# A change to a kernel

A Trainium2 kernel in Tile. Each change is traced through the code before it is run; then its result is given, and at the end why.

## The inputs

From the reference program:

~~~python
D_MODEL = 1024
BATCH = 1
SEQ = 512
DEPTH = 2
GRID_W = 64
CTX_LEN = 256
N_MOD = 9
D_FF = 2816
DEEPNORM_ALPHA = (2.0 * DEPTH) ** 0.25
DEEPNORM_BETA = (8.0 * DEPTH) ** -0.25
LN_EPS = 1e-6
GLA_HEADS = 4
GLA_DK = 32
GLA_DV = 64
GLA_GATE_RANK = 16
GLA_GATE_TAU = 16.0
GLA_CHUNK = 64
GLA_W = GLA_HEADS * GLA_DV
SWA_Q_HEADS = 8
SWA_KV_HEADS = 2
SWA_HEAD_DIM = 64
SWA_WINDOW = 128
SWA_BLOCK = 128
SWA_W = SWA_Q_HEADS * SWA_HEAD_DIM
ROPE_BASE = 10000.0
RWKV_HEADS = 4
RWKV_N = 64
RWKV_DECAY_RANK = 64
RWKV_A_RANK = 64
RWKV_GATE_RANK = 128
RWKV_GN_EPS = 64e-5
RWKV_W = RWKV_HEADS * RWKV_N
RWKV_SIZES = (RWKV_W, RWKV_W, RWKV_W, RWKV_DECAY_RANK, RWKV_DECAY_RANK,
              RWKV_A_RANK, RWKV_A_RANK, RWKV_GATE_RANK)
RWKV_IN = 3 * RWKV_W + 2 * RWKV_DECAY_RANK + 2 * RWKV_A_RANK + RWKV_GATE_RANK
D_IN = (2 * GLA_HEADS * GLA_DK + 2 * GLA_W + 2 * GLA_GATE_RANK
        + SWA_W + 2 * SWA_KV_HEADS * SWA_HEAD_DIM + RWKV_IN)
~~~

The reference program's inputs, by name, type and shape:

~~~text
x: float32 [1, 512, 1024]
c: float32 [1, 1024]
ctx: float32 [1, 256, 1024]
c_ctx: float32 [1024]
w_ada: float32 [2, 1024, 9216]
b_ada: float32 [2, 9216]
ffn1_wg: float32 [2, 1024, 2816]
ffn1_wu: float32 [2, 1024, 2816]
ffn1_wd: float32 [2, 2816, 1024]
ffn2_wg: float32 [2, 1024, 2816]
ffn2_wu: float32 [2, 1024, 2816]
ffn2_wd: float32 [2, 2816, 1024]
ln_g: float32 [2, 3, 1024]
ln_b: float32 [2, 3, 1024]
w_in: float32 [2, 1024, 2720]
w_out: float32 [2, 1024, 1024]
gla_gate_up: float32 [2, 2, 16, 128]
gla_gate_bias: float32 [2, 2, 128]
gla_norm_g: float32 [2, 256]
swa_sink: float32 [2, 8]
rwkv_mu: float32 [2, 1152]
rwkv_w0: float32 [2, 2, 256]
rwkv_w_up: float32 [2, 2, 64, 256]
rwkv_a0: float32 [2, 2, 256]
rwkv_a_up: float32 [2, 2, 64, 256]
rwkv_g_up: float32 [2, 128, 256]
rwkv_k_k: float32 [2, 256]
rwkv_k_a: float32 [2, 256]
rwkv_r_k: float32 [2, 4, 64]
rwkv_gn_g: float32 [2, 256]
rwkv_gn_b: float32 [2, 256]
~~~

## The kernel

This version passes the check below. Parts that the changes do not touch are left out, as marked.

~~~python
import math
from contextlib import ExitStack
import numpy as np
import concourse.bass as bass
import concourse.tile as tile
from concourse import mybir
F32 = mybir.dt.float32
BF16 = mybir.dt.bfloat16
F32R = mybir.dt.float32r
U32 = mybir.dt.uint32
AF = mybir.ActivationFunctionType
ALU = mybir.AluOpType
PSUM = bass.MemoryType.PSUM
DRAM = bass.MemoryType.DRAM
P = 128
D = 1024
KT = D // P
NX = 512
NC = 256
NT = NX + NC
DEPTH = 2
DFF = 2816
FT = DFF // P
GROUPS = (0, 4, 8, 12, 16, 19, 22)
GMAX = 5
NMOD = 9
ALPHA = (2.0 * DEPTH) ** 0.25
LN_EPS = 1e-6
GN_EPS = 64e-5
C0 = math.exp(-0.5)
TAU = 16.0
NEG = -1.0e30
V_BADA = 0
V_LNG = 72
V_LNB = 96
V_GB = 120
V_NG = 122
V_MU = 124
V_W0 = 133
V_A0 = 137
V_KK = 141
V_KA = 143
V_RK = 145
V_GG = 147
V_GNB = 149
V_SINK = 151
NV = 159
T_RW = 0
T_GQ = 9
T_GK = 10
T_GV = 11
T_GG = 13
T_SQ = 15
T_SK = 19
T_SV = 20
class Stream:
    def __init__(self, name, idx, n, side):
        self.name, self.idx, self.n, self.side = name, idx, n, side
        self.nb, self.nch, self.nseg = n // P, n // 32, n // 256
        self.alpha = None
X = Stream("x", 0, NX, "left")
C = Stream("c", 1, NC, "right")
def _consts():
# ... lines 64 to 104 left out
    c["i16"] = np.tile(np.eye(16, dtype=f)[None], (P, 1, 1))
# ... lines 106 to 143 left out
CONSTS = _consts()
class K:
    def __init__(self, ctx, tc, ins, out):
        self.ctx, self.tc, self.nc, self.ins, self.out = ctx, tc, tc.nc, ins, out
    def pool(self, es, name, side=None, bufs=1):
        return es.enter_context(self.tc.tile_pool(name=name, bufs=bufs, side=side))
    def setup(self):
        tc, nc, ctx = self.tc, self.nc, self.ctx
        self.cp = self.pool(ctx, "cp")
        self.wpool = {"m": (self.pool(ctx, "wm"), 2, 2)}
        self.stp = self.pool(ctx, "stp")
        self.open_psum(1, 3, 1)
        self.dp = ctx.enter_context(tc.tile_pool(name="dp", bufs=1, space=DRAM))
        X.up = self.pool(ctx, "upx")
        self.ces = ExitStack()
        C.up = self.pool(self.ces, "upc", "right")
        cc = self.cp.tile([P, KT, 2], F32, name="cc")
        nc.scalar.dma_start(cc, self.ins["cc"])
        self.sc = self.cp.tile([P, KT, 38], F32, name="sc")
        nc.vector.memset(self.sc, 0.0)
# ... lines 164 to 167 left out
        for l in range(DEPTH):
            v = self.cp.tile([P, NV], F32, name=f"vec{l}")
            nc.scalar.dma_start(v, self.ins["vec"][l])
            self.vec.append(v)
            self.ms.append([self.cp.tile([P, KT, 2], F32, name=f"ms{l}_{i}") for i in range(NMOD)])
            d = self.cp.tile([P, 34], F32, name=f"dv{l}")
# ... lines 174 to 179 left out
            nc.vector.tensor_scalar(d[:, 20:22], v[:, V_GB:V_GB + 2], -1.0, None, ALU.mult)
            self.dv.append(d)
        with ExitStack() as es:
            self.load_consts(self.pool(es, "tmp"), ("ones_s",))
            self.ones_r = self.cp.tile([P, P], F32R, name="ones_r")
            self.nc.scalar.activation(self.ones_r, self.c["ones_s"], AF.Copy)
        self.load_consts(self.cp, ("ident", "idp", "ones_m", "b64", "hm", "hs", "hq"))
        self.eps = self.cp.tile([P, 2], F32, name="eps")
        nc.vector.memset(self.eps[:, 0:1], LN_EPS)
        nc.vector.memset(self.eps[:, 1:2], GN_EPS)
        self.nsplit = 0
        self.nada, self.tail, self.pre = 8, None, {}
        self.wnames = []
        self.im1 = {s.name: [self.dp.tile([16, 4160], F32, name=f"im1{s.name}{i}") for i in range(2)] for s in (X, C)}
        self.im2 = {s.name: [self.dp.tile([16, 4160], F32, name=f"im2{s.name}{i}") for i in range(2)] for s in (X, C)}
        self.nbatch = 0
        self.rsd = [self.dp.tile([P, NX], F32, name=f"rsd{l}") for l in range(DEPTH)]
        self.spill = {(s.name, l): self.dp.tile([P, KT, s.n], F32, name=f"spill{s.name}{l}")
                      for s in (X, C) for l in range(DEPTH)}
    def load_consts(self, pool, names):
        for n in names:
            t = pool.tile(list(CONSTS[n].shape), F32, name=f"c_{n}")
            self.nc.scalar.dma_start(t, self.ins[f"c_{n}"])
            self.c[n] = t
    def open_psum(self, ln, mm, mi):
        self.pes = ExitStack()
        self.nbank = {"ln": ln, "mm": mm, "mi": mi}
        self.pm = self.psum_pool(self.pes, f"pm{mm}")
    def psum_pool(self, es, name):
        return es.enter_context(self.tc.tile_pool(name=name, bufs=1, space=PSUM))
    def pln(self, name):
        return self.pm.tile([P, 512], F32, name=name, tag="ln", bufs=self.nbank["ln"])
    def pmm(self, name):
        return self.pm.tile([P, 512], F32, name=name, tag="mm", bufs=self.nbank["mm"])
    def weights(self, es, s, raw, n):
        self.wpool["f"] = (self.pool(es, f"wf{s.name}{len(self.wnames)}", s.side), raw, n)
        self.wnames.append(0)
    def work_pool(self, es, s, name):
        pool = self.pool(es, name, s.side)
        self.load_consts(pool, ("eg",))
        s.eg = self.c["eg"]
        return pool
    def dump(self, name, t, n):
        pass
    def mark(self, name):
        pass
    def ada_chunk(self, l, ch):
# ... lines 227 to 231 left out
        ps = self.ada_ps
        for qt in range(4):
            w = self.wpool["f"][0].tile([P, 2, 256], F32, name=f"wa{l}_{ch}_{qt}", tag="wada", bufs=self.nada)
            nc.sync.dma_start(w, self.ins["ada"][l, ch, qt])
            for x in range(2):
                k = 2 * qt + x
                g = k % 4
                nc.tensor.matmul(ps[32 * g:32 * g + 32, :256], self.sc[:, k, 6 - 2 * cc:38 - 2 * cc], w[:, x, :],
                                 start=cc == 0 and k < 4, stop=cc == 3 and k >= 4)
        if cc < 3:
            return
        r = self.wpool["f"][0].tile([P, 2, 256], F32, name=f"adr{l}_{i}", tag="wada", bufs=self.nada)[:, 0]
        nc.vector.tensor_copy(r, ps[:, :256])
        def tail():
            for j in range(2):
                nc.tensor.matmul(ps[:, 256 + 8 * j:264 + 8 * j], r[:, j * P:(j + 1) * P], self.c["sel"],
                                 start=True, stop=True)
            b = self.vec[l][:, V_BADA + 8 * i:V_BADA + 8 * i + 8].rearrange("p (a j) -> p a j", j=2)
            nc.vector.tensor_tensor(self.ms[l][i].rearrange("p (a j) s -> p a j s", j=2),
                                    ps[:, 256:272].rearrange("p (j a s) -> p a j s", j=2, s=2),
                                    b.unsqueeze(3).to_broadcast([P, 4, 2, 2]), ALU.add)
        self.tail = tail
    def ada_tail(self):
        if self.tail is not None:
            t, self.tail = self.tail, None
            t()
    def ada_some(self, n):
        self.credit += n
        while self.credit >= 1 and self.pending:
            self.credit -= 1
            self.ada_chunk(*self.pending.pop(0))
    def ada_need(self, l, i):
        while any(x[0] < l or (x[0] == l and x[1] // 4 <= i) for x in self.pending):
            self.ada_chunk(*self.pending.pop(0))
        while self.pending and self.pending[0][1] % 4:
            self.ada_chunk(*self.pending.pop(0))
        self.ada_tail()
    def load_split(self, ap, k0, n, name, lane):
        nc = self.nc
        wp, nr, nw = self.wpool[lane]
        raw = wp.tile([P, 4, P], F32, name=f"r_{name}", tag="raw", bufs=nr)
        nc.sync.dma_start(raw[:, :n], ap[:, k0:k0 + n])
        hi = wp.tile([P, 4, P], F32R, name=f"h_{name}", tag="whi", bufs=nw)
        lo = wp.tile([P, 4, P], F32R, name=f"l_{name}", tag="wlo", bufs=nw)
        nc.scalar.activation(hi[:, :n], raw[:, :n], AF.Copy)
        self.nsplit += 1
        e = nc.vector if self.nsplit % 2 else nc.gpsimd
        e.tensor_tensor(lo[:, :n], raw[:, :n], hi[:, :n].bitcast(F32), ALU.subtract)
        return hi, lo
    def step(self, n):
        return 4 if n % 4 == 0 or n > 6 else (n + 1) // 2 if n > 4 else n
    def prefetch(self, ap, n, name, lane):
        step = self.step(n)
        for k0 in range(0, n, step):
            self.pre[name, k0] = self.load_split(ap, k0, min(step, n - k0), f"{name}_{k0}", lane)
    def products(self, outs, mh, ml, n, N, lane="f"):
        step = self.step(n)
        for k0 in range(0, n, step):
            w = min(step, n - k0)
            ws = [self.pre.pop((name, k0), None) or self.load_split(ap, k0, w, f"{name}_{k0}", lane) for _, ap, name in outs]
            for k in range(w):
                kk = k0 + k
                for (ps, _, _), (hi, lo) in zip(outs, ws):
                    for a, (wt, mv) in enumerate(((hi, mh), (lo, mh), (hi, ml))):
                        self.nc.tensor.matmul(ps[:, :N], wt[:, k, :], mv[kk][:, :N],
                                              start=kk == 0 and a == 0, stop=kk == n - 1 and a == 2)
    def product(self, ps, ap, mh, ml, n, N, name, lane="f"):
        nc = self.nc
        step = self.step(n)
        for k0 in range(0, n, step):
            w = min(step, n - k0)
            hi, lo = self.pre.pop((name, k0), None) or self.load_split(ap, k0, w, f"{name}_{k0}", lane)
            for k in range(w):
                for a, (wt, mv) in enumerate(((hi, mh), (hi, ml), (lo, mh))):
                    kk = k0 + k
                    nc.tensor.matmul(ps[:, :N], wt[:, k, :], mv[kk][:, :N],
                                     start=kk == 0 and a == 0, stop=kk == n - 1 and a == 2)
    def split(self, hi, lo, src):
        self.nc.scalar.activation(hi, src, AF.Copy)
        self.nc.gpsimd.tensor_tensor(lo, src, hi.bitcast(F32), ALU.subtract)
    def new_u(self, s, nm):
        s.uh = [s.up.tile([P, s.n], F32R, name=f"uh{s.name}{k}_{nm}", tag=f"uh{k}") for k in range(KT)]
        s.ul = [s.up.tile([P, s.n], F32R, name=f"ul{s.name}{k}_{nm}", tag=f"ul{k}") for k in range(KT)]
    def mod_vectors(self, s, l, i, ln):
        nc = self.nc
        nm = f"{s.name}{l}_{i}"
        sh, sc = self.ms[l][3 * i][:, :, s.idx], self.ms[l][3 * i + 1][:, :, s.idx]
        A = self.cp.tile([P, KT], F32, name=f"A{nm}", tag="mvA", bufs=3)
        B = self.cp.tile([P, KT], F32, name=f"B{nm}", tag="mvB", bufs=3)
# ... lines 321 to 331 left out
    def gate_vector(self, s, l, i):
        g = self.cp.tile([P, KT], F32, name=f"gt{s.name}{l}_{i}", tag="gt", bufs=3)
        self.nc.vector.tensor_scalar(g, self.ms[l][3 * i + 2][:, :, s.idx], 1.0 if i == 1 else 0.5, None, ALU.mult)
        return g
    def modulate(self, s, j, t, A, B, pool):
        nc = self.nc
        uf = pool.tile([P, s.n], F32, name="uf", tag="uf", bufs=2)
        nc.vector.tensor_scalar(uf, t, A[:, j:j + 1], B[:, j:j + 1], ALU.mult, ALU.add)
        self.split(s.uh[j], s.ul[j], uf)
    def ffn(self, s, l, f, pool, r, between=0, pmm=None, beside=False):
        nc = self.nc
        pmm = pmm or self.pmm
        i = 0 if f == 0 else 2
        n = s.n
        gt = None
        if f == 0 and l == 0:
            s.alpha = None
        self.mark(f"ffn{s.name}{l}{f}")
        H = {}
        def hidden(m):
            nm = f"{s.name}{l}{f}_{m}"
            if m == 0:
                pg, pu = pmm("pg" + nm), pmm("pu" + nm)
                self.products([(pg, self.ins["wg"][f, l, m], "g" + nm), (pu, self.ins["wu"][f, l, m], "u" + nm)],
                              s.uh, s.ul, KT, n)
            else:
                pg = pmm("pg" + nm)
                self.product(pg, self.ins["wg"][f, l, m], s.uh, s.ul, KT, n, "g" + nm)
                pu = pmm("pu" + nm)
                self.product(pu, self.ins["wu"][f, l, m], s.uh, s.ul, KT, n, "u" + nm)
            sg = pool.tile([P, n], F32, name="sg" + nm, tag="sg", bufs=2)
            if beside:
                nc.scalar.activation(sg, pg[:, :n], AF.Tanh, scale=0.5)
                nc.vector.scalar_tensor_tensor(sg, sg, 1.0, pg[:, :n], ALU.add, ALU.mult)
                nc.vector.scalar_tensor_tensor(sg, sg, 0.5, pu[:, :n], ALU.mult, ALU.mult)
            else:
                nc.scalar.activation(sg, pg[:, :n], AF.Silu)
                nc.vector.tensor_tensor(sg, sg, pu[:, :n], ALU.mult)
            h = pool.tile([P, n], F32R, name="hh" + nm, tag="hh", bufs=GMAX)
            hlo = pool.tile([P, n], F32R, name="hl" + nm, tag="hl", bufs=GMAX)
            self.split(h, hlo, sg)
            H[m] = h, hlo
            for j in range(2 * m, min(2 * m + 2, KT)):
                if s.alpha is not None:
                    s.alpha(j)
            self.ada_some(between)
        hidden(0)
        for gi, (k0, k1) in enumerate(zip(GROUPS[:-1], GROUPS[1:])):
            for m in range(k0 + 1, min(k1 + 1, FT)):
                hidden(m)
            if gt is None:
                self.ada_need(l, 3 * i + 2)
                gt = self.gate_vector(s, l, i)
            if k1 == FT:
                self.ada_need(l, 0)
            hh, hl = zip(*(H.pop(m) for m in range(k0, k1)))
            for j in range(KT):
                py = pmm(f"py{s.name}{l}{f}_{gi}_{j}")
                self.product(py, self.ins["wd"][f, l, j, :, k0:k1], hh, hl, k1 - k0, n, f"d{s.name}{l}{f}_{gi}_{j}")
                nc.vector.scalar_tensor_tensor(r[j], py[:, :n], gt[:, j:j + 1], r[j], ALU.mult, ALU.add)
                if gi == len(GROUPS) - 3:
# ... lines 393 to 395 left out
    def ln_shift(self, s, j, r, pool):
        nc = self.nc
        n = s.n
        if j == 0:
            s.shift = pool.tile([P, n], F32, name="shift", tag="shift")
            ps = self.pln("shift")
            h = pool.tile([P, n], F32R, name="shr", tag="uf", bufs=2)
            nc.scalar.activation(h, r[0], AF.Copy)
            nc.tensor.matmul(ps[:, :n], self.ones_r, h, start=True, stop=True)
            nc.scalar.activation(s.shift, ps[:, :n], AF.Copy)
        nc.gpsimd.tensor_tensor(r[j], r[j], s.shift, ALU.subtract)
    def ln_stat(self, s, j, r, pool):
        nc = self.nc
        n = s.n
        if j == 0:
            s.acc1 = pool.tile([P, n], F32, name="acc1", tag="sg", bufs=2)
            s.acc2 = pool.tile([P, n], F32, name="acc2", tag="sg", bufs=2)
# ... lines 413 to 415 left out
        s.sq = pool.tile([P, n], F32, name="sq", tag="uf", bufs=2)
# ... lines 417 to 421 left out
        if j == KT - 4:
            t = self.cp.tile([P, 1], F32, name="sqt", tag="sqt")
            nc.scalar.activation(t, s.acc2[:, 0:1], AF.Sqrt)
    def ln_apply(self, s, r, pool):
        nc = self.nc
        n = s.n
        self.mark("ln" + s.name)
        q = n // 4
        sv = self.pln("lnst"), self.pmm("lnsq")
        def stat(a, t, start, stop):
            for g in range(4):
                nc.tensor.matmul(sv[a][32 * g:32 * g + 32, :q], self.c["ones_m"], t[:, g * q:(g + 1) * q],
                                 start=start, stop=stop)
        def spread(ps, t):
            for g in range(4):
                nc.tensor.matmul(ps[:, g * q:(g + 1) * q], s.eg[:, g, :], t, start=True, stop=True)
        stat(0, s.acc1, True, False)
        stat(0, r[KT - 2], False, False)
        stat(1, s.acc2, True, False)
        stat(0, r[KT - 1], False, True)
        stat(1, s.sq, False, True)
        ms = pool.tile([P, 3, q], F32, name="lnms", tag="uf", bufs=2)
        nc.vector.tensor_copy(ms[:, 0], sv[0][:, :q])
        nc.scalar.activation(ms[:, 2], sv[0][:, :q], AF.Square)
        nc.vector.tensor_tensor(ms[:, 1], sv[1][:, :q], ms[:, 2], ALU.subtract)
        nc.scalar.activation(ms[:, 1], ms[:, 1], AF.Sqrt, bias=self.eps[:, 0:1])
        nc.vector.reciprocal(ms[:, 2], ms[:, 1])
        mean, rs = s.shift, pool.tile([P, n], F32, name="lnrs", tag="uf", bufs=2)
        mb = self.pmm("lnm")
        spread(mb, ms[:, 0])
        nc.scalar.activation(mean, mb[:, :n], AF.Copy)
        b = self.pln("lnb")
        spread(b, ms[:, 2])
        nc.scalar.activation(rs, b[:, :n], AF.Copy)
        for j in range(3, KT):
            nc.gpsimd.tensor_tensor(r[j], r[j], mean, ALU.subtract)
        return mean, rs
    def ln_next(self, s, l, i, ln, r, pool, rdst=None):
        nc = self.nc
        self.ada_need(l, 3 * i + 1)
        A, B = self.mod_vectors(s, l, i, ln)
        ll, li = ln
        ag = self.cp.tile([P, 2, KT], F32, name=f"ag{s.name}{l}_{i}", tag="agx" if s is X and i == 1 else "ag", bufs=1 if s is X and i == 1 else 3)
# ... lines 465 to 467 left out
        if i == 1:
            self.prefetch(self.ins["win"][l, 6], KT, f"i{s.name}{l}_6", "m")
        else:
            f = i // 2
            for w, x in (("wg", "g"), ("wu", "u")):
                self.prefetch(self.ins[w][f, l, 0], KT, f"{x}{s.name}{l}{f}_0", "f")
        mean, rs = self.ln_apply(s, r, pool)
        for j in range(KT):
            hi, lo = s.uh[j], s.ul[j]
            if j < 3:
                nc.vector.tensor_tensor(r[j], r[j], mean, ALU.subtract)
            t = pool.tile([P, s.n], F32, name="ut", tag="hh", bufs=GMAX)
            nc.vector.scalar_tensor_tensor(t, r[j], A[:, j:j + 1], rs, ALU.mult, ALU.mult)
            if j in (2, 5):
                nc.scalar.activation(t, t, AF.Identity, bias=B[:, j:j + 1])
                self.split(hi, lo, t)
            else:
                nc.scalar.activation(hi, t, AF.Identity, bias=B[:, j:j + 1])
                last = nc.vector.scalar_tensor_tensor(lo, t, B[:, j:j + 1], hi.bitcast(F32), ALU.add, ALU.subtract)
        def alpha(j):
            nc.vector.scalar_tensor_tensor(r[j], r[j], ag[:, 0, j:j + 1], rs, ALU.mult, ALU.mult)
            nc.scalar.activation(r[j], r[j], AF.Identity, bias=ag[:, 1, j:j + 1])
        if rdst is None:
            s.alpha = alpha
# ... lines 492 to 496 left out
        else:
            with self.tc.issue_after(last.ins):
                for j in range(KT):
                    alpha(j)
                    nc.scalar.dma_start(rdst[:, j, :], r[j])
    def ln_out(self, s, r, pool):
        nc = self.nc
        v = self.vec[DEPTH - 1]
        mean, rs = self.ln_apply(s, r, pool)
        for j in range(KT):
            if j < 3:
                nc.vector.tensor_tensor(r[j], r[j], mean, ALU.subtract)
            nc.vector.scalar_tensor_tensor(r[j], r[j], v[:, V_LNG + 16 + j:V_LNG + 17 + j], rs, ALU.mult, ALU.mult)
            nc.scalar.activation(r[j], r[j], AF.Identity, bias=v[:, V_LNB + 16 + j:V_LNB + 17 + j])
            nc.sync.dma_start(self.out[j * P:(j + 1) * P, :], r[j])
    def pmi(self, name):
        return self.pm.tile([P, 512], F32, name=name, tag="mi", bufs=self.nbank["mi"])
    def inproj(self, s, l, m, bank=None):
        ps = (bank or self.pmi)(f"pi{s.name}{l}_{m}")
        self.product(ps, self.ins["win"][l, m], s.uh, s.ul, KT, s.n, f"i{s.name}{l}_{m}", "m")
        return ps
    def rms(self, sq, n, w, psm, name, eps):
        nc, c = self.nc, self.c
        q = n // 4
        ps = psm("rs" + name)
        st = ps[:, 512:512 + q]
        for g in range(4):
            nc.tensor.matmul(st[32 * g:32 * g + 32, :], c["hm"], sq[:, g * q:(g + 1) * q], start=True, stop=True)
        nc.scalar.activation(w, st, AF.Sqrt, bias=eps)
        nc.vector.reciprocal(w, w)
        nc.vector.tensor_tensor(sq.rearrange("p (g t) -> p g t", g=4), w.unsqueeze(1).to_broadcast([P, 4, q]),
# ... lines 528 to 530 left out
    def rw_feature(self, s, l, m, pool, dst, bank):
        nc = self.nc
        n = s.n
        ps = self.inproj(s, l, m, bank)
        F = pool.tile([P, n + 2], F32, name=f"rwF{l}_{m}", tag="rwF")
        S = pool.tile([P, n], F32, name=f"rwS{l}_{m}", tag="rwS")
        nc.gpsimd.memset(F[:, 0:1], 0.0)
        nc.gpsimd.memset(F[:, n + 1:n + 2], 0.0)
        nc.scalar.activation(F[:, 1:n + 1], ps[:, :n], AF.Copy)
        nc.gpsimd.tensor_tensor(S, F[:, 0:n], F[:, 2:n + 2], ALU.add)
        d = self.dv[l]
        nc.scalar.activation(dst, ps[:, :n], AF.Copy, scale=d[:, 9 + m:10 + m])
        nc.vector.scalar_tensor_tensor(dst, S, d[:, m:m + 1], dst, ALU.mult, ALU.add)
    def rwkv(self, s, l, wy, y, state, lanes=None, psi=None):
        nc, c = self.nc, self.c
        vec = self.vec[l]
        n = s.n
        nm = f"{s.name}{l}"
        self.mark("rwkv" + nm)
        alone = lanes is not None
        with ExitStack() as es:
            if alone:
                fp, lanes = lanes
            else:
                fp = self.pool(es, f"rwf{nm}", s.side)
                sp = self.pool(es, f"rws{nm}", s.side)
                pp = self.psum_pool(es, f"rwp{nm}")
                lanes = [(sp, lambda name: pp.tile([P, 512], F32, name=name, tag="l", bufs=3))] * 2
            self.load_consts(fp, ("rwm", "lvm", "rst64", "i16"))
            wup = fp.tile([P, 256], F32, name="wup")
            aup = fp.tile([P, 256], F32, name="aup")
            gup = fp.tile([P, 256], F32, name="gup")
            nc.sync.dma_start(wup, self.ins["wup"][l])
            nc.sync.dma_start(aup, self.ins["aup"][l])
            nc.sync.dma_start(gup, self.ins["gup"][l])
            T = [{}, {}]
            if l == 0:
                z = lanes[0][0].tile([P, 520], F32, name="zero", tag="GM")
# ... lines 569 to 571 left out
            def feature(name, m, p=None):
                t = fp.tile([P, n], F32, name=f"{name}_{m}", tag=name, bufs=1 if p is None else 2)
                self.rw_feature(s, l, m, lanes[0][0], t, psi)
                for q in ((0, 1) if p is None else (p,)):
                    T[q][name] = t
                return t
            class Lane:
                pass
            def lane(p):
                ln = Lane()
                ln.p, ln.T, ln.y = p, T[p], y[p]
                ln.sp, ln.psm = lanes[p]
                ln.fsp = lanes[0][0]
                ln.w = (wup, aup, gup)
                ln.wy, ln.VU, ln.vts, ln.seen, ln.seenp, ln.state = wy, None, set(), set(), set(), state
                if wy:
                    T[p]["pr"] = fp.tile([P, n], F32, name=f"pr{p}", tag="pr", bufs=2 if alone else 1)
                return ln
            def project(p):
                sp, psm = lanes[0][0], lanes[p][1]
                kx = feature("kx", 2 + p, p)
                k = fp.tile([P, n], F32, name=f"kk{p}", tag="kk", bufs=2)
                sq = sp.tile([P, n], F32, name=f"ksq{p}", tag="rwS")
# ... lines 595 to 600 left out
                nc.vector.scalar_tensor_tensor(k, kx, vec[:, V_KK + p:V_KK + p + 1], k, ALU.mult, ALU.mult)
                T[p]["kk"] = k
                yield
                if wy:
                    feature("rr", p, p)
                    yield
                feature("vv", 4 + p, p)
                yield
            pairs = ((0, 1), (1, 0)) if s is X else ((0, 0),)
            def batch(ln, segs):
                return self.rw_batch(s, l, ln, segs, segs is pairs[-1])
            feature("zw", 6)
            nc.scalar.activation(T[0]["zw"], T[0]["zw"], AF.Tanh)
            feature("za", 7)
            if alone:
                a = lane(0)
                ba = batch(a, pairs[0])
                next(ba)
# ... lines 619 to 621 left out
            def others():
                for _ in project(1):
                    yield
                if wy:
                    feature("zg", 8)
                    nc.scalar.activation(T[0]["zg"], T[0]["zg"], AF.Tanh, scale=0.5)
                    nc.vector.tensor_scalar(T[0]["zg"], T[0]["zg"], 0.5, 0.5, ALU.mult, ALU.add)
                    yield
            def finish(ln):
                if wy:
                    self.mark("  rwout" + nm)
                    self.rw_out(s, l, ln)
                    self.dump(f"{s.name}mix{6 + ln.p}_{l}", ln.y, n)
            if alone:
                for _ in ba:
                    pass
                b = lane(1)
                bb = batch(b, pairs[0])
                next(bb)
# ... lines 641 to 653 left out
            for p in range(2):
                ln = lane(p)
                for segs in pairs:
                    for _ in batch(ln, segs):
                        pass
                    yield
                finish(ln)
    def rw_values(self, ln, nm, seg, dst):
        nc = self.nc
        pv = ln.psm("tv" + nm)
        for a in range(2):
            t0 = seg * 256 + a * P
            nc.tensor.transpose(pv[:, a * P:(a + 1) * P], ln.T["vv"][:, t0:t0 + P], self.c["ident"])
        for d in dst:
            for c2 in range(2):
                hs = slice(64 * c2, 64 * c2 + 64)
                nc.scalar.activation(ln.VU[hs, d, c2::2].rearrange("p a h t -> p a (h t)"),
                                     pv[hs, :256].rearrange("p (a t) -> p a t", a=2), AF.Copy)
    def rw_inverse16(self, s, ln, GM, Xt, new):
# ... lines 673 to 679 left out
        B = GM[:, :, :, :, 1, :].rearrange("p d h a t -> p (d h a) t")
# ... lines 681 to 683 left out
        N, M = sq16(new("sg", [272], 2)), new("sg", [272], 2)
# ... lines 685 to 688 left out
        Y = new("TY", [512])
        T = Y[:, 272:336]
# ... lines 691 to 693 left out
        AX = mybir.AxisListType.X
# ... lines 695 to 713 left out
        O = sq16(new("sg", [272], 2))
# ... lines 715 to 720 left out
    def rw_batch(self, s, l, ln, segs, end):
# ... lines 722 to 724 left out
        wup, aup, _ = ln.w
        nm = f"{s.name}{l}{p}{segs[0]}"
        self.mark("  batch" + nm)
        W = 256
        sl = [slice(g * W, g * W + W) for g in segs]
        pc = slice(p * P, (p + 1) * P)
        H = [slice(0, 64), slice(64, 128)]
        def new(tag, shape, bufs=1):
            return sp.tile([P] + shape, F32, name=f"{tag}{nm}", tag=tag, bufs=bufs)
        r4 = lambda a: a.rearrange("p (c t) -> p c t", c=4)
        ra = lambda a: a.rearrange("p (a c t) -> p a c t", a=2, c=2)
        KB = new("KB", [2, 2, 4, 64])
        kt, bt = KB[:, :, :, 0::3, :], KB[:, :, :, 1:3, :]
        KR = new("KR", [2, 12, 64])
        L = new("L", [2, W])
        er = new("er", [2, 4, 65])
        HB = new("HB", [2, 2, 4, 64])
# ... lines 742 to 744 left out
            nc.tensor.matmul(ps[:, 0:256], wup[H[d], pc], T["zw"][H[d], sl[d]], start=True, stop=True)
            nc.tensor.matmul(ps[:, 256:512], aup[H[d], pc], T["za"][H[d], sl[d]], start=True, stop=True)
# ... lines 747 to 755 left out
        DC = []
# ... lines 757 to 770 left out
        VU = [ln.VU[:, i] for i in vi]
# ... lines 772 to 785 left out
                nc.vector.tensor_tensor(kap[:, :, 1 - c2], ra(T["kk"][:, sl[d]])[:, :, c2], ek[:, :, c2], ALU.mult)
# ... lines 787 to 799 left out
        GM = new("GM", [2, 2, 2, 6, 64])
# ... lines 801 to 826 left out
        R = new("KB", [2, 2, 2, 2, 64])
# ... lines 828 to 851 left out
        for lv in range(2):
            ML = new("ML", [512]).rearrange("p (i t) -> p i t", t=64)
            nc.gpsimd.tensor_tensor(ML, GM[:, :, :, :, 1, :].rearrange("p d h a t -> p (d h a) t"),
                                    c["lvm"][:, lv].unsqueeze(1).to_broadcast([P, 8, 64]), ALU.mult)
            TT = new("TY", [512]).rearrange("p (i t) -> p i t", t=64)
# ... lines 857 to 861 left out
            Y = new("TY", [512]).rearrange("p (i t) -> p i t", t=64)
# ... lines 863 to 879 left out
        RP = new("HB", [2, 2, 4, 64])
        PSI = new("L", [2, 4, 64])
# ... lines 882 to 917 left out
        pz = ln.psm("cz" + nm).rearrange("p (n d t) -> p n d t", n=4, d=2)
        py = None
# ... lines 920 to 923 left out
        for n in range(4):
# ... lines 925 to 938 left out
            if not fin:
                if s is C and end and n == 3:
                    zn = self.stp.tile([P, 2, 64], F32, name=f"Z{nm}{n}", tag=f"Zst{p}")
                else:
                    zn = sp.tile([P, 2, 64], F32, name=f"Z{nm}{n}", tag="Z", bufs=2)
# ... lines 944 to 951 left out
    def rw_out(self, s, l, ln):
# ... lines 953 to 955 left out
        sq = ln.fsp.tile([P, n], F32, name=f"rosq{l}{p}", tag="rwS")
        ps = ln.psm("rom")
# ... lines 958 to 975 left out
    def gla(self, s, l, wy, o, state, env, psi=None):
# ... lines 977 to 979 left out
        nm = f"{s.name}{l}"
        self.mark("gla" + nm)
        if True:
# ... lines 983 to 987 left out
            w = wp.tile([P, 4, P], F32, name=f"r_z{nm}", tag="raw", bufs=nr)
# ... lines 989 to 995 left out
            z = ep.tile([P, n], F32, name="glz", tag="glz")
            nc.scalar.activation(z, ps[:, :n], AF.Copy)
            ps = self.inproj(s, l, T_GK, psi)
            kq = ep.tile([P, 2, n], F32, name=f"glkq{nm}", tag="glkq")
# ... lines 1000 to 1005 left out
            def gates(m):
                ps = self.inproj(s, l, T_GG + m, psi)
                g = ep.tile([P, n], F32, name=f"glg{m}", tag=f"glx{m}" if env["early"] is None else f"glg{m}")
                nc.scalar.activation(g, ps[:, :n], AF.Tanh, scale=0.5)
                nc.vector.scalar_tensor_tensor(g, g, 1.0, ps[:, :n], ALU.add, ALU.mult)
                gate.append(g)
# ... lines 1012 to 1020 left out
            full = lambda t, b=1, pool=sp: pool.tile([P, n], F32, name=f"{t}{nm}", tag=t, bufs=b)
            self.load_consts(fp, ("glm", "rst32"))
            gu = fp.tile([P, 256], F32, name="ggu")
            nc.sync.dma_start(gu, self.ins["ggu"][l])
            vtok = fp.tile([P, nb, 256], F32, name="glvt")
            def values(m):
                ps = self.inproj(s, l, T_GV + m, psi)
                v = full("gla_e")
                nc.vector.tensor_copy(v, ps[:, :n])
                pt = psm("glvt")[:, 0:512].rearrange("p (a t) -> p a t", t=P)
                for tb in range(nb):
                    nc.tensor.transpose(pt[:, tb, :], v[:, tb * P:(tb + 1) * P], c["ident"])
                nc.scalar.activation(vtok[:, :, m * P:(m + 1) * P], pt[:, :nb, :], AF.Copy)
# ... lines 1034 to 1038 left out
            cc = fp.tile([P, 2, n], F32, name=f"glc{nm}", tag="glc")
            for d in range(2):
                a, e = full("glKS", 2), full("gla_e")
                x = fp.tile([P, n], F32, name=f"glx{d}", tag=f"glx{d}")
# ... lines 1043 to 1058 left out
            for d in range(2):
# ... lines 1060 to 1062 left out
                if wy:
                    Q = fp.tile([P, n], F32, name=f"glqd{d}")
# ... lines 1065 to 1067 left out
                Dc = sp.tile([P, nch], F32, name=f"glD{d}")
                nc.vector.tensor_copy(Dc, cv(ed)[:, :, end])
                D.append(Dc)
                h = fp.tile([P, n], F32, name=f"glkh{d}")
# ... lines 1072 to 1075 left out
            def double(w):
                for d in range(2):
                    Dv = D[d].rearrange("p (m s) -> p m s", s=2)
                    kv = kh[d].rearrange("p (m s t) -> p m s t", s=2, t=w)
                    bc = [P, n // (2 * w), w]
                    nc.vector.tensor_tensor(kv[:, :, d], kv[:, :, d], Dv[:, :, 1 - d:2 - d].to_broadcast(bc), ALU.mult)
                    if wy:
                        qv = qd[d].rearrange("p (m s t) -> p m s t", s=2, t=w)
                        nc.gpsimd.tensor_tensor(qv[:, :, 1 - d], qv[:, :, 1 - d], Dv[:, :, d:d + 1].to_broadcast(bc), ALU.mult)
                    D2 = sp.tile([P, n // (2 * w)], F32, name=f"glD{d}_{w}")
                    nc.vector.tensor_tensor(D2, Dv[:, :, 0], Dv[:, :, 1], ALU.mult)
                    D[d] = D2
            def states():
                Sall, kt = [], []
                pt = psm("glkt").rearrange("p (d a t) -> p d a t", d=2, t=P)
                for d in range(2):
                    for tb in range(nb):
                        nc.tensor.transpose(pt[:, d, tb, :], kh[d][:, tb * P:(tb + 1) * P], c["ident"])
                    kt.append(sp.tile([P, nb, P], F32, name=f"glkt{d}", tag="glkt", bufs=2))
# ... lines 1095 to 1098 left out
                U = psm("glU").rearrange("p (d a t) -> p d a t", d=2, t=64)
# ... lines 1100 to 1104 left out
                for d in range(2):
                    S = fp.tile([P, nb, 64], F32, name=f"glS{d}")
# ... lines 1107 to 1111 left out
                    for a, b in zip(order, order[1:] + [None]):
                        if b is None:
                            if s is X:
                                break
                            dst = self.stp.tile([P, 64], F32, name=f"glSe{d}_{l}", tag=f"glSe{d}")
# ... lines 1117 to 1129 left out
            Acc = ep.tile([P, 4, nb, 32], F32, name="glA", tag="glz")
# ... lines 1131 to 1149 left out
            for lv in range(5):
                hb = 1 << lv
                v4 = lambda a: a.rearrange("p (m s t) -> p m s t", s=2, t=hb)
                QS = full("glQS", 2)
                sh = [P, n // (2 * hb), hb]
                if lv == 0:
                    nc.gpsimd.tensor_copy(v4(QS)[:, :, 0, :], v4(lg[1])[:, :, 0, :])
                    nc.gpsimd.tensor_copy(v4(QS)[:, :, 1, :], v4(lg[0])[:, :, 1, :])
                    KS = k
                else:
                    KS = full("glKS", 2)
# ... lines 1161 to 1174 left out
            A = [w.tile([P, 2, nb, P], F32, name=f"glB{p}", tag=t) for p, (w, t) in enumerate(((ep, "glkq"), (fp, "glc")))]
# ... lines 1176 to 1229 left out
            for p in range(2):
                w = sp.tile([P, n // 4], F32, name=f"glw{p}", tag="glw")
# ... lines 1232 to 1235 left out
    def swa_tables(self, s, pool):
        if s is X:
            self.load_consts(pool, ("rope", "prm"))
    def swa_in(self, s, l, m, t, pool, psm, psi):
        nc, c = self.nc, self.c
        ps = self.inproj(s, l, m, psi)
        nc.scalar.activation(t, ps[:, :s.n], AF.Copy)
        if s is X and m != T_SV:
# ... lines 1244 to 1248 left out
            w = pool.tile([P, NX], F32, name="ropet", tag="ropet", bufs=1)
# ... lines 1250 to 1254 left out
    def swa(self, s, l, wy, o, state, es, psm, pss, side, kv):
# ... lines 1256 to 1259 left out
        nm = f"{s.name}{l}"
        self.mark("swa" + nm)
        if True:
            fp = self.pool(es, f"swf{nm}", side)
            sp = self.pool(es, f"sws{nm}", side, 2)
            if s is X:
                idb = fp.tile([P, P], BF16, name="idb" + nm)
                nc.vector.tensor_copy(idb, c["ident"])
                swf = sp.tile([P, 2, P], F32, name="swf" + nm, tag="ropet", bufs=1)
                nc.scalar.dma_start(swf, self.ins["c_swm"])
                swm = fp.tile([P, 2, P], BF16, name="swm" + nm)
                nc.vector.tensor_copy(swm, swf)
            def stacked(a, m, name):
                t = fp.tile([P, 2, 2, m], F32R, name=name + nm)
                for g in range(2):
                    src = a[64 * g:64 * g + 64, :m]
                    own, other = slice(64 * g, 64 * g + 64), slice(64 - 64 * g, 128 - 64 * g)
                    for hs in (own, other):
                        nc.scalar.activation(t[hs, g, 0], src, AF.Copy)
                    nc.vector.tensor_tensor(t[own, g, 1], src, t[own, g, 0].bitcast(F32), ALU.subtract)
                    nc.gpsimd.tensor_tensor(t[other, g, 1], src, t[own, g, 0].bitcast(F32), ALU.subtract)
                return t
            k, v = kv
            vtok = (self.stp if s is C else fp).tile([P, nb, P], F32, name=f"swvt{nm}", tag="swvt" + s.name)
# ... lines 1284 to 1292 left out
            KC = stacked(state["k"], NC, "swKC")
            KX = stacked(k, n, "swKX") if s is X else None
            sink8 = fp.tile([P, 8], F32, name="swsk" + nm)
            nc.vector.tensor_scalar(sink8, vec[:, V_SINK:V_SINK + 8], 1.0 / sc, None, ALU.mult)
            def queries(j):
                q = o[j]
                QS = sp.tile([P, 2, n], F32R, name=f"swQS{j}", tag="swQS", bufs=2)
                for g in range(2):
                    own, other = slice(64 * g, 64 * g + 64), slice(64 - 64 * g, 128 - 64 * g)
                    nc.scalar.activation(QS[own, g], q[own], AF.Copy)
                    e = nc.vector if g else nc.gpsimd
                    e.tensor_tensor(QS[other, g], q[own], QS[own, g].bitcast(F32), ALU.subtract)
                return QS
            yield
            nxt = queries(0)
            for j in range(4):
                QS, nxt = nxt, queries(j + 1) if j < 3 else None
                for qb in range(nb):
# ... lines 1311 to 1316 left out
                    PT = sp.tile([P, 2, 5, P], F32, name="swPT", tag="swPT")
                    ws = []
                    for g in range(2):
                        h = j + 4 * g
                        qs = QS[:, g, qb * P:(qb + 1) * P]
                        st = sp.tile([P, 4], F32, name="swst", tag="swst", bufs=4)
                        e = sp.tile([P, 642], F32, name="swSs", tag="swSs", bufs=4)
                        S = pss("swS")
# ... lines 1325 to 1360 left out
    def mix(self, s, l, alone, state):
        wy = s is X or l < DEPTH - 1
        nm = f"{s.name}{l}"
        with ExitStack() as es:
            mo = [None] * KT
            def outs(name, js):
                if not wy:
                    return
                mp = self.pool(es, f"{name}{nm}", s.side)
                for j in js:
                    mo[j] = mp.tile([P, s.n], F32, name=f"mo{j}_{nm}")
            def bank(pool, tag, bufs, w=512):
                return lambda name: pool.tile([P, w], F32, name=name, tag=tag, bufs=bufs)
# ... lines 1374 to 1406 left out
            else:
# ... lines 1408 to 1414 left out
                with ExitStack() as e2:
# ... lines 1416 to 1421 left out
                    k = (self.stp if s is C else wi).tile([P, s.n], F32, name=f"swk{nm}", tag="swk" + s.name)
                    v = wi.tile([P, s.n], F32, name="swv", tag="swv")
# ... lines 1424 to 1438 left out
    def wout(self, s, l, r, pool):
# ... lines 1440 to 1443 left out
        gt = self.gate_vector(s, l, 1)
        if s is X:
            rs = pool.tile([P, n], F32, name="rsb", tag="hl", bufs=GMAX)
# ... lines 1447 to 1458 left out
    def first(self, s, between):
        nc = self.nc
        with ExitStack() as es:
            rp = self.pool(es, f"r{s.name}0", s.side)
            pool = self.work_pool(es, s, f"f{s.name}0")
            r = [rp.tile([P, s.n], F32, name=f"r{s.name}0_{j}") for j in range(KT)]
            self.weights(es, s, 8 if s is C else 4, 3 if s is C else 2)
            self.ada_need(0, 1)
            A, B = self.mod_vectors(s, 0, 0, None)
# ... lines 1468 to 1472 left out
            with ExitStack() as e2:
                pmm = None
                if s is C:
                    pp = self.psum_pool(e2, "mmc")
                    pmm = lambda name: pp.tile([P, 512], F32, name=name, tag="mmc", bufs=2)
                self.ffn(s, 0, 0, pool, r, between, pmm, s is X)
            self.ln_next(s, 0, 1, (0, 0), r, pool, self.spill[s.name, 0])
    def rest(self, s, l, between):
        with ExitStack() as es:
            rp = self.pool(es, f"r{s.name}{l + 1}", s.side)
            pool = self.work_pool(es, s, f"f{s.name}{l + 1}")
            r = [rp.tile([P, s.n], F32, name=f"r{s.name}{l + 1}_{j}") for j in range(KT)]
# ... lines 1485 to 1513 left out
def layout(inputs):
# ... lines 1515 to 1521 left out
    def cols(w):
        L, kk, mm = w.shape
        return w.reshape(L, kk // P, P, mm // P, P).transpose(0, 3, 2, 1, 4)
# ... lines 1525 to 1551 left out
    def put(c0, x):
        n = x.shape[1] // P
        v[:, :, c0:c0 + n] = x.reshape(DEPTH, n, P).transpose(0, 2, 1)
# ... lines 1555 to 1571 left out
    return m
def build(tc, ins, out):
    with ExitStack() as ctx:
        K(ctx, tc, ins, out).run()
def kernel(**inputs):
# ... lines 1577 to 1579 left out
    arrays, ins = {}, {}
    for name, a in layout(inputs).items():
        arrays[f"in_{name}"] = a
        ins[name] = nc.dram_tensor(f"in_{name}", a.shape, mybir.dt.from_np(a.dtype), kind="ExternalInput").ap()
    out = nc.dram_tensor("out_0", (D, NX), F32, kind="ExternalOutput").ap()
# ... lines 1585 to 1589 left out
~~~

## The check

Each version is built for the chip and then run in the instruction-level simulator with its race detector on. The run must end, and the outputs must be finite and agree with the reference within bounds. A version can fail by a data race, a semaphore race, a deadlock, NaN or inf, wrong values, a read of memory that it has not written, or a refusal by the build. The simulator fills memory that was never written with NaN and refuses most reads of bytes that still belong to an earlier tile. Tile gives a tile its slot at its first write; tiles of one tag take their slots in the order in which the code first writes them, while other ready work may be reordered; a deadlock over slots is found when the kernel is built.

## Change 1, to the kernel above

~~~diff
--- before.py
+++ after.py
@@ -286,15 +286,18 @@
             self.pre[name, k0] = self.load_split(ap, k0, min(step, n - k0), f"{name}_{k0}", lane)
     def products(self, outs, mh, ml, n, N, lane="f"):
         step = self.step(n)
-        for k0 in range(0, n, step):
-            w = min(step, n - k0)
-            ws = [self.pre.pop((name, k0), None) or self.load_split(ap, k0, w, f"{name}_{k0}", lane) for _, ap, name in outs]
-            for k in range(w):
-                kk = k0 + k
-                for (ps, _, _), (hi, lo) in zip(outs, ws):
-                    for a, (wt, mv) in enumerate(((hi, mh), (lo, mh), (hi, ml))):
-                        self.nc.tensor.matmul(ps[:, :N], wt[:, k, :], mv[kk][:, :N],
-                                              start=kk == 0 and a == 0, stop=kk == n - 1 and a == 2)
+        ws = {}
+        for k in range(n):
+            if k % step == 0:
+                for _, ap, name in outs:
+                    ws[name, k] = self.pre.pop((name, k), None) or self.load_split(ap, k, min(step, n - k), f"{name}_{k}", lane)
+            for ps, _, name in outs:
+                for i, wt in enumerate(ws[name, k - k % step]):
+                    self.nc.tensor.matmul(ps[:, :N], wt[:, k % step, :], mh[k][:, :N], start=k == 0 and i == 0, stop=False)
+        for k in range(n):
+            for ps, _, name in outs:
+                self.nc.tensor.matmul(ps[:, :N], ws[name, k - k % step][0][:, k % step, :], ml[k][:, :N],
+                                      start=False, stop=k == n - 1)
     def product(self, ps, ap, mh, ml, n, N, name, lane="f"):
         nc = self.nc
         step = self.step(n)
@@ -467,23 +470,23 @@
         self.new_u(s, f"{l}_{i}")
         if i == 1:
             self.prefetch(self.ins["win"][l, 6], KT, f"i{s.name}{l}_6", "m")
+            if s is X:
+                self.prefetch(self.ins["win"][l, 7], KT, f"i{s.name}{l}_7", "f")
         else:
             f = i // 2
             for w, x in (("wg", "g"), ("wu", "u")):
                 self.prefetch(self.ins[w][f, l, 0], KT, f"{x}{s.name}{l}{f}_0", "f")
         mean, rs = self.ln_apply(s, r, pool)
+        ts = []
         for j in range(KT):
-            hi, lo = s.uh[j], s.ul[j]
             if j < 3:
                 nc.vector.tensor_tensor(r[j], r[j], mean, ALU.subtract)
-            t = pool.tile([P, s.n], F32, name="ut", tag="hh", bufs=GMAX)
+            t = pool.tile([P, s.n], F32, name="ut", tag="hh" if j < GMAX else "hl", bufs=GMAX)
             nc.vector.scalar_tensor_tensor(t, r[j], A[:, j:j + 1], rs, ALU.mult, ALU.mult)
-            if j in (2, 5):
-                nc.scalar.activation(t, t, AF.Identity, bias=B[:, j:j + 1])
-                self.split(hi, lo, t)
-            else:
-                nc.scalar.activation(hi, t, AF.Identity, bias=B[:, j:j + 1])
-                last = nc.vector.scalar_tensor_tensor(lo, t, B[:, j:j + 1], hi.bitcast(F32), ALU.add, ALU.subtract)
+            nc.scalar.activation(s.uh[j], t, AF.Identity, bias=B[:, j:j + 1])
+            ts.append(t)
+        for j in range(KT):
+            last = nc.vector.scalar_tensor_tensor(s.ul[j], ts[j], B[:, j:j + 1], s.uh[j].bitcast(F32), ALU.add, ALU.subtract)
         def alpha(j):
             nc.vector.scalar_tensor_tensor(r[j], r[j], ag[:, 0, j:j + 1], rs, ALU.mult, ALU.mult)
             nc.scalar.activation(r[j], r[j], AF.Identity, bias=ag[:, 1, j:j + 1])
@@ -528,10 +531,11 @@
                                 c["hq"].unsqueeze(2).to_broadcast([P, 4, q]), ALU.mult)
         nc.tensor.matmul(ps[:, :n], c["hs"], sq, start=True, stop=True)
         return ps[:, :n]
-    def rw_feature(self, s, l, m, pool, dst, bank):
+    def rw_feature(self, s, l, m, pool, dst, bank, ps=None):
         nc = self.nc
         n = s.n
-        ps = self.inproj(s, l, m, bank)
+        if ps is None:
+            ps = self.inproj(s, l, m, bank)
         F = pool.tile([P, n + 2], F32, name=f"rwF{l}_{m}", tag="rwF")
         S = pool.tile([P, n], F32, name=f"rwS{l}_{m}", tag="rwS")
         nc.gpsimd.memset(F[:, 0:1], 0.0)
@@ -569,9 +573,9 @@
                 nc.gpsimd.memset(z, 0.0)
                 for x in self.im2[s.name]:
                     nc.sync.dma_start(x.rearrange("a b -> (a b)").rearrange("(p e) -> p e", e=520), z)
-            def feature(name, m, p=None):
+            def feature(name, m, p=None, ps=None):
                 t = fp.tile([P, n], F32, name=f"{name}_{m}", tag=name, bufs=1 if p is None else 2)
-                self.rw_feature(s, l, m, lanes[0][0], t, psi)
+                self.rw_feature(s, l, m, lanes[0][0], t, psi, ps)
                 for q in ((0, 1) if p is None else (p,)):
                     T[q][name] = t
                 return t
@@ -609,9 +613,14 @@
             pairs = ((0, 1), (1, 0)) if s is X else ((0, 0),)
             def batch(ln, segs):
                 return self.rw_batch(s, l, ln, segs, segs is pairs[-1])
-            feature("zw", 6)
+            pz = [None, None]
+            if s is X:
+                pz = [(b or self.pmi)(f"pi{nm}_{m}") for b, m in ((psi, 6), (psi or lanes[0][1], 7))]
+                self.products([(ps, self.ins["win"][l, m], f"i{nm}_{m}") for ps, m in zip(pz, (6, 7))],
+                              s.uh, s.ul, KT, n, "m")
+            feature("zw", 6, ps=pz[0])
             nc.scalar.activation(T[0]["zw"], T[0]["zw"], AF.Tanh)
-            feature("za", 7)
+            feature("za", 7, ps=pz[1])
             if alone:
                 a = lane(0)
                 ba = batch(a, pairs[0])
~~~

### Trace

1. The diff, hunk by hunk.
 a. `products`: the per-block weight list becomes a dict `ws` over all k. A first loop runs hi and lo weights against `mh`; a second runs hi weights against `ml`. Tags `raw`, `whi`, `wlo`; PSUM `ps` of each output.
 b. `ln_next`, i == 1, s is X: an added prefetch of `win[l, 7]` in lane "f".
 c. `ln_next`: eight `ut` tiles, five in tag `hh`, three in `hl`, kept in `ts`; all `s.uh[j]` are written first, all `s.ul[j]` after.
 d. `rw_feature` and `feature` take an optional `ps`.
 e. `rwkv`: for X, features 6 and 7 come from one `products` call in lane "m", with banks from `psi` or `pmi`, and `psi` or `lanes[0][1]`.

2. Arithmetic of (a). For n = 8, `step(8)` is 4. Old terms per k: hi·mh, lo·mh, hi·ml. New first loop: `enumerate(ws[...])` over the pair (hi, lo), each with `mh[k]`. `start` is true at k = 0, i = 0 only. The second loop adds hi·`ml[k]`, with `stop` at k = 7. The same 24 matmuls reach each output, with one start apiece. pg and pu are separate [P, 512] F32 tiles, 2 KiB per partition and so a bank each; one start cannot clear the other's bits. The sums agree with the old ones but for order.

3. Index check of (a). At k = 5, `k - k % step` is 4 and the slice is `wt[:, 1, :]`; at k = 7 it is 3. The key was stored at k = 4. `self.pre.pop((name, k), None)` uses 0 and 4, the same k0 values as `prefetch`. Indices close.

4. Lifetimes of (a). Which weight tiles are live together? `load_split` takes `hi = wp.tile(..., tag="whi", bufs=nw)` and `lo` likewise in `wlo`. Old loop: block 0 needs g_0 and u_0 and finishes all three terms before block 4's tiles are needed, so two slots suffice without prefetch. New loop: the hi tile of block 0 is read again in the second loop by `ws[name, k - k % step][0][:, k % step, :]`, after the first loop has used block 4. lo tiles and raw tiles end earlier: lo at its last first-loop matmul, raw at its split.

5. Slot count in `first`. `self.weights(es, s, 8 if s is C else 4, 3 if s is C else 2)` and `self.wpool["f"] = (pool, raw, n)` give nw = 2 for X and 3 for C. `self.ffn(s, 0, 0, ...)` calls `hidden(0)`, which at m == 0 calls `self.products([...], s.uh, s.ul, KT, n)` in the default lane "f". Lines 1468-1472 are left out; whatever they hold, the printed call makes two outputs of two blocks each, four hi tiles in all.

6. X by hand, nw = 2, loads made inside `products`.
 - k = 0: hi g_0 takes slot 0, hi u_0 slot 1. lo likewise.
 - k = 0..3: 16 matmuls, hi and lo, into pg and pu.
 - k = 4: `load_split` writes lo after hi. hi g_4 needs a `whi` slot. lo slots come free, since lo g_0 is done after k = 3. hi g_0 and hi u_0 still have readers: the second loop at k = 0..3.
 - Second loop on pg, k = 0: it accumulates into the same `ps[:, :N]` as the first loop's k = 4..7 matmuls, so it follows them as a write after a write. Those need hi g_4.
 - So hi g_4 waits for the release of g_0 or u_0; g_0's release waits for pg's second loop; that waits for pg's first loop at k = 4, which reads hi g_4. A cycle.

7. Could freeing u_0 first break the cycle? Its release waits for pu's second loop, which follows pu's first loop at k = 4..7, which reads u_4. u_4 is first written after g_4 in the same tag, and needs a slot too. Both held slots lead back to the unwritten second-block tiles. Moving the pg and pu matmuls against each other does not help, as each output's chain is blocked on its own block 4. If the left-out lines prefetch, the order g_0, g_4, u_0, u_4 fills the slots with g_0 and g_4. k = 0 of pu then needs u_0; if pg alone ran ahead, g_0 could come free after its second loop. That is a softer case, but old `products` would itself have interleaved at k = 0..3 and relied on such reordering; the printed lines show no such prefetch in `first`.

8. C, nw = 3: g_0, u_0, g_4 fill the slots and u_4 waits. pg's whole chain has its weights; if its second loop were scheduled ahead of pu's k = 4, g_0 would come free and u_4 could load. In code order it cannot. So C is possible trouble; X is certain. The `rest` line that sets its slots is left out.

9. (b): who owns the lane "f" tiles for `i X l _7`? `first` opens the "f" pool in its `es` and ends with `self.ln_next(s, 0, 1, ...)`; the `with` then closes. The tiles stay in `self.pre` and are read in `rwkv`, after their pool is closed. Old code used lane "m", whose pool is in `ctx`, for the same purpose. Later pools may take those bytes, so this is a second fault, a use after release; it comes later in the program than step 6. Names agree: `f"i{s.name}{l}_7"` against `f"i{nm}_{m}"`.

10. Lane "m" in (e): `wm` has nw = 2, hi 6_0 and 6_4 fill it, and 7's tiles come from "f" through `self.pre`, so `whi` in "m" needs no third slot there. The PSUM banks of `psi` depend on left-out lines of `mix`; no claim is made.

11. (c): five `hh` slots and three of the five `hl` slots, each [P, n] at 4 bytes as before; no tag needs a ninth. For j = 2 and 5, hi = round(t + B) and lo = (t + B) − hi, as the other j already did. `last` is set at j = 7, before `issue_after(last.ins)`. VectorE reads t and hi after their writers through Tile's dependencies. `A` and `B` are written by `mod_vectors` before use. This closes.

12. (d): with `ps` given, `ps[:, :n]` is read after `products` stops the group; F and S are unchanged. For C, `ps` is None and `inproj` runs. Closed.

13. Weighing. The faults are the `whi` cycle for X in `first` (step 6), which needs only printed constants, 4 live hi tiles against 2 slots, and the closed "f" pool (step 9). The cycle is independent of engine reordering, sits in the first FFN, and is a slot deadlock that the build finds before anything is simulated. Forecast: the build reports a deadlock over the weight slots.

Verdict before the run: it deadlocks (chance of passing: 3 in 100).

### Result

The version deadlocked.

~~~text
DeadlockException: Deadlock detected!
Tile agx1_1_28201 (needed by I-28202, InstTensorScalarPtr from kernel.py::468) is waiting for a slot of tag 'agx' of pool 'cp' (bufs=1); all of that tag's slots are held by agx0_1_9565.
Tile h_gx00_0_4_6338 (needed by I-6340, InstActivation from kernel.py::276) is waiting for a slot of tag 'whi' of pool 'wfx1' (bufs=2); all of that tag's slots are held by h_gx00_0_0_6310, h_ux00_0_0_6316.
Tile r_ux00_1_0_6443 (needed by I-6444, InstDMACopy from kernel.py::273) is waiting for a slot of tag 'raw' of pool 'wfx1' (bufs=4); all of that tag's slots are held by r_gx00_0_4_6336, r_gx00_1_0_6406, r_gx00_1_4_6424, r_ux00_0_4_6342.
Tile agx0_2_22431 (needed by I-22432, InstTensorScalarPtr from kernel.py::468) is waiting for a slot of tag 'ag' of pool 'cp' (bufs=3); all of that tag's slots are held by agc0_2_14425, agc1_0_17660, agc1_1_20545.
Tile gtc1_0_18186 (needed by I-18187, InstTensorScalarPtr from kernel.py::337) is waiting for a slot of tag 'gt' of pool 'cp' (bufs=3); all of that tag's slots are held by gtc0_1_14060, gtc0_2_15091, gtx0_0_6856.
Tile wa1_12_3_9335 (needed by I-9336, InstDMACopy from kernel.py::235) is waiting for a slot of tag 'wada' of pool 'wfx1' (bufs=3); all of that tag's slots are held by wa1_12_0_9323, wa1_12_1_9327, wa1_12_2_9331.
Tile h_ix0_2_0_9806 (needed by I-9808, InstActivation from kernel.py::276) is waiting for a slot of tag 'whi' of pool 'wm' (bufs=2); all of that tag's slots are held by h_ix0_6_0_9586, h_ix0_6_4_9592.
Tile r_ix0_0_0_9859 (needed by I-9860, InstDMACopy from kernel.py::273) is waiting for a slot of tag 'raw' of pool 'wm' (bufs=2); all of that tag's slots are held by r_ix0_2_0_9804, r_ix0_2_4_9822.
Tile h_oc0_1_4_14147 (needed by I-14149, InstActivation from kernel.py::276) is waiting for a slot of tag 'whi' of pool 'wfc2' (bufs=3); all of that tag's slots are held by h_oc0_0_0_14087, h_oc0_0_4_14105, h_oc0_1_0_14129.
[cut]
~~~

## Trying a fix

Step 6 found it: `h_gx00_0_4` lacks a `whi` slot in `wfx1` (bufs=2), held by `h_gx00_0_0` and `h_ux00_0_0`. The listing is cut. Finishing each output before the next loads needs two slots; the step 9 prefetch goes too, leaving feature 7 in `wm`.

~~~diff
--- before.py
+++ after.py
@@ -287,15 +287,13 @@
     def products(self, outs, mh, ml, n, N, lane="f"):
         step = self.step(n)
-        ws = {}
-        for k in range(n):
-            if k % step == 0:
-                for _, ap, name in outs:
-                    ws[name, k] = self.pre.pop((name, k), None) or self.load_split(ap, k, min(step, n - k), f"{name}_{k}", lane)
-            for ps, _, name in outs:
-                for i, wt in enumerate(ws[name, k - k % step]):
+        for ps, ap, name in outs:
+            ws = {}
+            for k in range(n):
+                if k % step == 0:
+                    ws[k] = self.pre.pop((name, k), None) or self.load_split(ap, k, min(step, n - k), f"{name}_{k}", lane)
+                for i, wt in enumerate(ws[k - k % step]):
                     self.nc.tensor.matmul(ps[:, :N], wt[:, k % step, :], mh[k][:, :N], start=k == 0 and i == 0, stop=False)
-        for k in range(n):
-            for ps, _, name in outs:
-                self.nc.tensor.matmul(ps[:, :N], ws[name, k - k % step][0][:, k % step, :], ml[k][:, :N],
+            for k in range(n):
+                self.nc.tensor.matmul(ps[:, :N], ws[k - k % step][0][:, k % step, :], ml[k][:, :N],
                                       start=False, stop=k == n - 1)
     def product(self, ps, ap, mh, ml, n, N, name, lane="f"):
@@ -471,6 +469,4 @@
         if i == 1:
             self.prefetch(self.ins["win"][l, 6], KT, f"i{s.name}{l}_6", "m")
-            if s is X:
-                self.prefetch(self.ins["win"][l, 7], KT, f"i{s.name}{l}_7", "f")
         else:
             f = i // 2
~~~

Each output holds two hi and two lo tiles, and its `mh` pass frees the lo tiles and its `hi`·`ml` pass the hi tiles before the next output's blocks need slots; the order g_0, g_4, u_0, u_4 also matches `prefetch`. Feature 7 reuses the slots of feature 6 in `wm`. No allocation grows. The remaining risk is the second PSUM tile of `pz`, whose bank count rests partly on left-out lines of `mix`, and likely a fault hidden so far by the deadlock; both weigh less than the closed cycle. Chance of passing: 82 in 100.

The patched version passed the check.

The run confirms that two slots per output suffice; the patched version was not run on a chip. The patch cures the fault, for the check. It gives up part of the change: in code order the second output's `mh` products now follow the first's `ml` products, and the early load of `win[l, 7]` is gone. No run tested that removal alone, so the fault of step 9 remains unproven.

## Why change 1 failed

The rule comes from the code and the message: a tile that a later sweep reads again keeps its slot until that sweep, and both sweeps of an output accumulate in one `ps`, so the reread cannot go ahead of the first sweep's second block. The old loop was protected because it finished hi·mh, lo·mh and hi·ml on one block before loading the next. The message's other lines are likely the backlog of this cycle.

On a chip. The build stops while the instructions are being ordered, so no program exists and nothing reaches a chip.

The trace in hindsight. The forecast was right, and steps 6 and 7 decided it.

Step 9 goes further than the runs bear out: "so this is a second fault, a use after release". The message names no such fault, and the patched version drops the prefetch, so its pass shows nothing about it. Tile's release of a tile depends on all its accessors, so the bytes of a closed pool likely wait for the later reads. Step 13 counts "the closed "f" pool (step 9)" as a fault on the same ground.

Steps 5 to 7 left open a prefetch in `first`; the held pair, g block 0 and u block 0, shows none for X. Step 8's doubt about C is settled too: `gtc0_0` no longer holds a `gt` slot while the later `gtc1_0` waits for one, so all the readers of C's first gate had been ordered and C got past its first FFN. Step 10 left the banks open; the patched version meets no fault there, with its outputs taken one after the other.

To carry over. When a loop nest is split so that a second sweep rereads tiles from a rotating tag, count the tiles live at once for every caller's `bufs`, since accumulating both sweeps in one PSUM tile fixes their order.
